# A change to a kernel

A Trainium2 kernel in Tile for eight cores. Each change is traced through the code before it is run; then its result is given, and at the end why.

## The inputs

From the reference program:

~~~python
D_MODEL = 1024
BATCH = 1
SEQ = 512
DEPTH = 2
CTX_LEN = 256
GRID_W = 64
RMS_EPS = 1e-6
D_FF = 4 * D_MODEL
RW_HEADS = 8
RW_HEAD_DIM = 64
RW_WIDTH = RW_HEADS * RW_HEAD_DIM
RW_DECAY_RANK = 64
RW_ICLR_RANK = 64
RW_GATE_RANK = 128
RW_VRES_RANK = 32
RW_GN_EPS = 64e-5
RW_SPLIT = (RW_WIDTH, 2 * RW_WIDTH, 3 * RW_WIDTH,
            3 * RW_WIDTH + RW_DECAY_RANK,
            3 * RW_WIDTH + 2 * RW_DECAY_RANK,
            3 * RW_WIDTH + 2 * RW_DECAY_RANK + RW_ICLR_RANK,
            3 * RW_WIDTH + 2 * RW_DECAY_RANK + 2 * RW_ICLR_RANK)
RW_COLS = 3 * RW_WIDTH + 2 * RW_DECAY_RANK + 2 * RW_ICLR_RANK + RW_GATE_RANK
GLA_HEADS = 4
GLA_DK = 64
GLA_DV = 128
GLA_KW = GLA_HEADS * GLA_DK
GLA_VW = GLA_HEADS * GLA_DV
GLA_QKV_W = 2 * GLA_KW + GLA_VW
GLA_GATE_RANK = 16
GLA_TAU = 16.0
GLA_CHUNK = 64
GLA_SPLIT = (GLA_QKV_W, GLA_QKV_W + GLA_GATE_RANK, GLA_QKV_W + 2 * GLA_GATE_RANK)
GLA_COLS = GLA_QKV_W + 2 * GLA_GATE_RANK + GLA_VW
~~~

The reference program's inputs, by name, type and shape, before any split over the cores:

~~~text
x: bfloat16 [1, 512, 1024]
c: bfloat16 [1, 1024]
ctx: bfloat16 [1, 256, 1024]
c_ctx: bfloat16 [1024]
w_in: bfloat16 [2, 1024, 5536]
rw_mu: bfloat16 [2, 1920]
rw_w0: bfloat16 [2, 2, 512]
rw_w_up: bfloat16 [2, 2, 64, 512]
rw_a0: bfloat16 [2, 2, 512]
rw_a_up: bfloat16 [2, 2, 64, 512]
rw_g_up: bfloat16 [2, 128, 512]
rw_k_k: bfloat16 [2, 512]
rw_k_a: bfloat16 [2, 512]
rw_r_k: bfloat16 [2, 8, 64]
rw_gn_w: bfloat16 [2, 512]
rw_gn_b: bfloat16 [2, 512]
rw_vres_down: bfloat16 [1, 512, 32]
rw_vres_up: bfloat16 [1, 32, 512]
rw_vres_bias: bfloat16 [1, 512]
rw_out: bfloat16 [2, 512, 1024]
gla_conv: bfloat16 [2, 3, 1024]
gla_alpha_up: bfloat16 [2, 2, 16, 256]
gla_alpha_bias: bfloat16 [2, 2, 256]
gla_norm_w: bfloat16 [2, 128]
gla_out: bfloat16 [2, 512, 1024]
merge_out: bfloat16 [2, 1024, 1024]
mlp_w1: bfloat16 [2, 1024, 4096]
mlp_w2: bfloat16 [2, 4096, 1024]
ada_w: bfloat16 [2, 1024, 6144]
ada_b: bfloat16 [2, 6144]
norm_mix_pre: bfloat16 [2, 1024]
norm_mix_post: bfloat16 [2, 1024]
norm_ffn_pre: bfloat16 [2, 1024]
norm_ffn_post: bfloat16 [2, 1024]
~~~

## The kernel

This version passes the check below. Parts that the changes do not touch are left out, as marked.

~~~python
import math
import concourse.bass as bass
import concourse.tile as tile
from concourse import mybir
BF = mybir.dt.bfloat16
F32 = mybir.dt.float32
AF = mybir.ActivationFunctionType
OP = mybir.AluOpType
GROUPS = [list(range(8))]
EIGHT = ("core_a", "core_b", "hbm")
DBG = None
def input_shard_spec():
# ... lines 13 to 38 left out
HALF = (slice(0, 64), slice(64, 128))
LAT = slice(0, 512)
CTX = slice(512, 768)
LO, CO = 2, 516
class Kern:
    def __init__(self, tc, ins, outs):
        self.tc, self.nc, self.ins, self.out = tc, tc.nc, ins, outs[0]
# ... lines 46 to 55 left out
    def p2(self):
        return self.pp.tile([128, 1024], F32, name="p2", tag="p2", bufs=2)
    def p1(self):
        return self.pp.tile([128, 512], F32, name="p1", tag="p1", bufs=4)
    def mm(self, out, lhsT, rhs, start=True, stop=True):
        return self.nc.tensor.matmul(out, lhsT, rhs, start=start, stop=stop)
    def warm(self, n, behind=None):
        ps = self.p1()
# ... lines 64 to 67 left out
    def act(self, out, in_, func=AF.Copy, **kw):
        i = self.nc.scalar.activation(out, in_, func, **kw)
        if func in (AF.Tanh, AF.Ln):
            assert (func == AF.Tanh) == (self.tset == 0)
            self.after(i, self.tload, False)
            self.tops.append(i)
        return i
    def after(self, a, b, sync=True):
        c = mybir.DependencyClass.Sync if sync else mybir.DependencyClass.NoSync
        self.tc.add_manual_dep(a.ins, b.ins.name, mybir.DependencyInfo(c, mybir.DependencyReason.DATA), reason="order")
    tsets = ("exp_and_others", "natural_log_exp_and_others")
    def table(self, t, behind=()):
        i = self.nc.scalar.preload_act_table_set(self.tsets[t])
        for p in list(self.tops) + list(behind):
            self.after(i, p, False)
        self.tset, self.tload, self.tops = t, i, []
# ... lines 84 to 88 left out
    def allgather(self, dst, src, pat):
        with self.tc.collective(replica_groups=GROUPS, shared_outs=[dst], sems=1) as cc:
            n = cc.remote_dma_broadcast_einops(dst, src, remote_sem=cc.sems[0], repeat=pat)
            cc.wait_inc(cc.sems[0], n, acquire=[dst])
    def alltoall(self, dst, src, pat):
        with self.tc.collective(replica_groups=GROUPS, shared_outs=[dst], sems=1) as cc:
            n = cc.remote_dma_broadcast_einops(dst, src, remote_sem=cc.sems[0], rearrange=pat)
            cc.wait_inc(cc.sems[0], n, acquire=[dst])
# ... lines 97 to 99 left out
        self.act(out, in_, AF.Ln, scale=scale, bias=b)
        self.tops.append(self.act(out, out, AF.Exp, scale=-0.5))
# ... lines 102 to 104 left out
    def consts(self):
# ... lines 106 to 112 left out
        self.idb = cp.tile([128, 128], BF, name="idb")
# ... lines 114 to 120 left out
    def consts_late(self):
# ... lines 122 to 142 left out
        self.selgq = cp.tile([128, 2, 64], BF, name="selgq")
        self.selgk = cp.tile([128, 2, 64], BF, name="selgk")
        nc.vector.tensor_scalar(out=self.selgq[:], in0=selr[:], scalar1=0.5 * 64 ** -0.5, scalar2=None, op0=OP.mult)
        nc.vector.tensor_scalar(out=self.selgk[:], in0=selk[:], scalar1=0.5, scalar2=None, op0=OP.mult)
        idv = cp.tile([128, 128], BF, name="idv")
        nc.vector.tensor_copy(out=idv[:], in_=ident[:])
        nc.vector.tensor_scalar(out=idv[64:128, :], in0=ident[64:128, :], scalar1=0.5, scalar2=None, op0=OP.mult)
        self.idv = idv
# ... lines 151 to 162 left out
        self.fb = []
# ... lines 164 to 169 left out
        inc = cp.tile([128, 64], BF, name="inc")
# ... lines 171 to 177 left out
        self.inc, self.stx = inc, stx
        self.incg = cp.tile([128, 64], BF, name="incg")
        self.after(nc.vector.tensor_scalar(out=self.incg[:], in0=inc[:], scalar1=1.0 / 16, scalar2=None, op0=OP.mult), self.scins, False)
# ... lines 181 to 196 left out
        dv = nc.vector
        mDT = cp.tile([128, 64], BF, name="mDT")
        mMG = cp.tile([128, 128], BF, name="mMG")
        self.after(dv.scalar_tensor_tensor(out=mDT[:], in0=stx[:], scalar=-1.0, in1=m16[:], op0=OP.mult, op1=OP.mult), self.scins, False)
        self.after(dv.tensor_copy(out=mMG[:, 0:64], in_=stx[:]), self.scins, False)
        self.after(dv.tensor_copy(out=mMG[:, 64:128], in_=inc[:]), self.scins, False)
# ... lines 203 to 205 left out
        self.after(dv.tensor_tensor(out=mD[:], in0=stt[:], in1=m16[:], op=OP.mult), self.scins, False)
        self.after(dv.tensor_tensor(out=mL2[:], in0=stt[:], in1=m32[:], op=OP.mult), self.scins, False)
        self.after(dv.tensor_tensor(out=mL1[:], in0=mL2[:], in1=mD[:], op=OP.subtract), self.scins, False)
        self.after(dv.tensor_tensor(out=mL2[:], in0=stt[:], in1=mL2[:], op=OP.subtract), self.scins, False)
        self.mDT, self.mMG, self.mD, self.mL1, self.mL2 = mDT, mMG, mD, mL1, mL2
    def vecs_a(self):
        nc, ins = self.nc, self.ins
        cc = self.cp.tile([16, 128], BF, name="cc")
# ... lines 214 to 223 left out
        self.cc, self.vra, self.xr = cc, vr, xr
    def silu_c(self):
        nc = self.nc
        ps = self.pp.tile([128, 2048], BF, name="pt", tag="p2", bufs=2)
# ... lines 228 to 230 left out
        th = self.cp.tile([128, 2, 8], F32, name="cth")
# ... lines 232 to 242 left out
    def vecs_b(self):
        nc, ins, pid = self.nc, self.ins, self.pid
# ... lines 245 to 249 left out
        def dup(nm):
            src = ins[nm]
            src = src[:, 0, :] if len(src.shape) == 3 else src[:, :]
# ... lines 253 to 276 left out
    def layer_consts(self, l):
# ... lines 278 to 291 left out
        pv = self.sp.tile([128, 8], F32, name="pv", tag="pv", bufs=2)
# ... lines 293 to 295 left out
        self.pv = pv
# ... lines 297 to 303 left out
    def load_proj(self, l, gate):
        nc, ins, pid = self.nc, self.ins, self.pid
        w = ins["w_in"]
        hp = pid // 2
        t = self.wp.tile([128, 8, 896], BF, name="wproj")
        nc.gpsimd.memset(t[:, :, 784:832], 0.0)
        nc.gpsimd.memset(t[:, :, 848:896], 0.0)
        def ld(c0, n, col):
            src = w[l, :, bass.ds(col, n)] if not isinstance(col, int) else w[l, :, col:col + n]
# ... lines 313 to 324 left out
        self.wproj = t
    def load_gate(self, l, gate):
        nc, pid, w = self.nc, self.pid, self.ins["w_in"]
        t2 = self.wp.tile([128, 8, 320], BF, name="wgate")
# ... lines 329 to 332 left out
        self.wgate = t2
    def load_small(self, l):
        nc, ins = self.nc, self.ins
# ... lines 336 to 350 left out
        if l == 1:
# ... lines 352 to 354 left out
            vu = self.wp.tile([32, 64], BF, name="wvu")
# ... lines 356 to 358 left out
        nc, ins = self.nc, self.ins
# ... lines 360 to 381 left out
        ps = self.p1()
# ... lines 383 to 407 left out
    def rstd(self, src, n, scale=1.0):
# ... lines 409 to 411 left out
        ps = self.p1()
# ... lines 413 to 417 left out
    def parts(self, n):
# ... lines 419 to 433 left out
    def residual(self, l, x, m, n, gain, scale=1.0):
# ... lines 435 to 445 left out
    def lowrank(self, h):
        ps = self.p1()
        p3 = ps[:].rearrange("p (j f) -> p j f", j=4)
# ... lines 449 to 453 left out
        stage = self.bp.tile([128, 8, 4, 96], BF, name="stage", tag="stage")
        self.allgather(stage[:], lr[:], "R p k f -> S p R k f")
        return stage
    def gather(self, h, n):
        ev = self.bp.tile([128, 8, 8, 96], BF, name="every", tag="every", bufs=2)
# ... lines 459 to 463 left out
    def proj(self, ev, w, c0, m, k_tiles=8, ctx=True):
        ps = self.p2()
# ... lines 466 to 471 left out
    def perm(self, ap, col):
        if col:
            return ap.rearrange("p (r w) -> p w r", w=64)
        return ap.rearrange("p (w r) -> p w r", r=8)
    def seqv(self, ap):
        return ap.rearrange("p (w r) -> p w r", r=8)
    def projmix(self, ev, c0, m, cols, fb, big=False):
        w = self.wproj
        if big:
            pl = self.p2()
            pc = pl[:, 512:1024]
        else:
            pl, pc = self.p1(), self.p1()
        for k in range(8):
            self.mm(pl[0:m, 0:512], w[:, k, c0:c0 + m], ev[:, :, k, 0:64], start=k == 0, stop=k == 7)
        for k in range(8):
            self.mm(pc[0:m, 0:256], w[:, k, c0:c0 + m], ev[:, :, k, 64:96], start=k == 0, stop=k == 7)
        for rows, col in cols:
            i = self.nc.vector.tensor_copy(out=self.seqv(fb[rows, LO:LO + 512]), in_=self.perm(pl[rows, 0:512], col))
            self.act(fb[rows, CO:CO + 256], pc[rows, 0:256])
        return i
    def mix(self, i, fb):
        ps = self.p2()
        for s, o in ((LAT, LO), (CTX, CO - 512)):
            for n, j in enumerate((1, 0, 2)):
                d = self.dg[:, i, 0 if (j == 2 and i < 4) else j, :]
                self.mm(ps[:, s], d, fb[:, s.start + o + j - 1:s.stop + o + j - 1], start=n == 0, stop=n == 2)
        return ps
# ... lines 500 to 503 left out
        return self.sp.tile(shape, dt, name=name, tag="i%d" % i)
    def mm768(self, ps, lhsT, rhs, m=128, po=0):
        for s in (LAT, CTX):
            self.mm(ps[po:po + m, s], lhsT, rhs[:, s])
    def quad(self, n, fn, chunks=range(12)):
        for c in chunks:
            for h in HALF:
                o, a, b = fn(h, c)
                self.mm(o, a, b)
    def logits(self, f, up, bias):
        ps = self.p2()
        for s in (LAT, CTX):
            w = (s.stop - s.start) // 64
            for h in HALF:
                self.mm(ps[h, s].rearrange("p (c n) -> p c n", n=64), self.e0[h, :],
                        self.us[h, bias, :].unsqueeze(1).broadcast_to([64, w, 64]), True, False)
            for c in range(s.start // 64, s.stop // 64):
                for h in HALF:
                    self.mm(ps[h, 64 * c:64 * c + 64], f[h, 64 * c:64 * c + 64], self.us[h, up, :], False, 64 * c + 64 == s.stop)
        return ps
    def cums(self, lw, mask):
        ps = self.p2()
        self.quad(64, lambda h, c: (ps[h, 64 * c:64 * c + 64], lw[h, c, :], mask[h, :]))
        return ps
# ... lines 528 to 535 stand in the diff
    def c3(self, ap):
        return ap.rearrange("p (c t) -> p c t", t=64)
    def layer(self, l, x, hown, ev, stage):
        nc, sp = self.nc, self.sp
        dv, po = nc.vector, nc.gpsimd
        rcol, gcol = (l == 1), (l == 0)
        full = slice(0, 128)
        A0, A1 = HALF
        n = 96 if l == 0 else 64
        pv = self.pv
        fb = self.fb
        def t768(name, tag=None, dt=BF):
            return sp.tile([128, 768], dt, name=name, tag=tag or name)
        def t12(name, tag=None, dt=BF):
            return sp.tile([128, 12, 64], dt, name=name, tag=tag or name)
        vv, f_wd, f_ad, f_rk = t768("vv"), t768("f_wd"), t768("f_ad"), t768("f_rk")
        f_gd, f_gqk, ald = t768("f_gd"), t768("f_gqk"), t768("ald")
        def silu(out, ps, rows):
            th = t768("th", dt=F32)
            self.act(th[rows, :], ps[rows, 0:768], AF.Tanh, scale=0.5)
            dv.scalar_tensor_tensor(out=out[rows, :], in0=th[rows, :], scalar=1.0, in1=ps[rows, 0:768], op0=OP.add, op1=OP.mult)
        def flip(dst, src, neg=False):
            ps = self.p2()
            self.quad(64, lambda h, c: (ps[h, 64 * c:64 * c + 64], src(h, c), self.idb[h, h]))
            self.act(dst, self.c3(ps[:, 0:768]), AF.Copy, scale=-1.0 if neg else 1.0)
# ... lines 561 to 568 left out
        def cat(t):
            return t[:].rearrange("p d c -> p (d c)")
        def sel(w, src):
            ps = self.p2()
            self.mm768(ps, w, src)
            return ps
        QR = sp.tile([128, 12, 2, 64], BF, name="QR")
        Kb, Bb = t12("Kb", "qs"), t12("Bb")
        kr, rd, rkp, kq, kk = t768("kr"), t768("rd"), t768("rkp"), t768("kq"), t768("kk")
        e1, e2, e3 = t768("e1"), t768("e2"), t768("e3")
        kf, ae, tha = t768("kf"), t768("ae"), t768("tha")
        lw = t12("lw")
        self.table(0)
        with self.tc.manual_schedule(engines={mybir.EngineType.PE, mybir.EngineType.Activation, mybir.EngineType.DVE}):
# ... lines 583 to 592 left out
            thw = t768("thw", dt=F32)
# ... lines 594 to 598 left out
            if l == 1:
                vtmp = t768("vtmp", "Bt")
                vf_ = sp.tile([64, 768], F32, name="vvf", tag="UW")
# ... lines 602 to 615 left out
            lam = self.lastv(ps, "lam")
            self.act(e2[:], ps[:, 0:768], AF.Exp)
            dv.tensor_tensor(out=ae[:], in0=ae[:], in1=e3[:], op=OP.mult)
            if l == 1:
# ... lines 620 to 622 left out
                vds = sp.tile([32, 768], BF, name="vds", tag="Kt")
                dv.tensor_copy(out=vds[:], in_=ps[0:32, 0:768])
            ps = sel(cat(self.selk), f_rk)
            dv.tensor_tensor(out=kr[:], in0=ps[:, 0:768], in1=kf[:], op=OP.mult)
            dv.tensor_tensor(out=Kb[:], in0=self.c3(kr[:]), in1=self.c3(e3[:]), op=OP.mult)
            self.table(1, [sqk])
            psq = sel(self.bdo[:], kq)
            kn = t768("kn", "GQ", F32)
            self.rsq(kn[:], psq[:, 0:768], 1.0, 1)
            ps = self.cums(lw, self.stx)
            self.act(e1[:], ps[:, 0:768], AF.Exp)
            ps = sel(cat(self.selr), f_rk)
            self.act(rd[:], ps[:, 0:768])
            dv.tensor_tensor(out=QR[:, :, 1, :], in0=self.c3(ps[:, 0:768]), in1=self.c3(e2[:]), op=OP.mult)
            pk = sel(cat(self.kks), f_rk)
# ... lines 638 to 643 stand in the diff
            po.tensor_copy(out=self.vfirst[:], in_=vv[A0, :])
            self.ada_load(1, gate)
        else:
            vda = self.bp.tile([32, 8, 768], BF, name="vda", tag="every", bufs=2)
            self.allgather(vda[:], vds[:], "R p f -> S p R f")
        self.load_tail(l, gate)
        DT = t12("DT")
# ... lines 651 to 829 stand in the diff
        bv = sp.tile([128, 384], F32, name="bv", tag="thw")
        for i, h in enumerate(HALF):
            self.mm(bon[h, 0:hw], self.rkw[:], rkp[:, hw * i:hw * i + hw])
            self.mm(gg[h, 0:hw], self.gu[:], f_gd[:, hw * i:hw * i + hw])
            po.tensor_copy(out=vh[h, 0:hw], in_=vv[A0, hw * i:hw * i + hw])
        dv.tensor_tensor(out=bv[:, 0:hw], in0=bon[:, 0:hw], in1=vh[:, 0:hw], op=OP.mult)
        dv.tensor_scalar(out=bv[:, 0:hw], in0=bv[:, 0:hw], scalar1=self.gnb, scalar2=None, op0=OP.add)
        self.act(gsb[:, 0:hw], gg[:, 0:hw])
        yr, yg = self.p1(), self.p1()
        groups = {}
        def ymm(ps, c, lhsT, rhs, last=False):
            h = HALF[c // nh]
            key = (ps.name, h.start)
            o = 64 * (c % nh)
            i = self.mm(ps[h, o:o + 64], lhsT, rhs, key not in groups, last)
            grp = groups.setdefault(key, [])
            if grp:
                self.after(i, grp[0], False)
            if last:
                for j in grp[1:]:
# ... lines 850 to 865 stand in the diff
                if col:
                    fn(ysend[rows, :, 0:48], A0, lambda ap: ap[A0, 0:384].rearrange("p (w r) -> p r w", r=8))
                    fn(ysend[rows, :, 48:64], A1, lambda ap: ap[A1, 0:128].rearrange("p (w r) -> p r w", r=8))
                else:
                    fn(ysend[rows, 0:6, 0:64], A0, lambda ap: ap[A0, 0:384].rearrange("p (r w) -> p r w", w=64))
                    fn(ysend[rows, 6:8, 0:64], A1, lambda ap: ap[A1, 0:128].rearrange("p (r w) -> p r w", w=64))
                fn(ysend[rows, :, 64:96], A1, lambda ap: ap[A1, 128:384].rearrange("p (r w) -> p r w", w=32))
            else:
                for i, h in enumerate(HALF):
                    if col:
# ... lines 876 to 881 stand in the diff
        self.mm(yc[:, 0:hw], self.cen[:], yb[:, 0:hw])
        ysq = sp.tile([128, 384], BF, name="ysq", tag="e1")
        self.act(ysq[:, 0:hw], yc[:, 0:hw], AF.Square)
        var = self.p1()
        self.mm(var[:, 0:hw], self.om[:], ysq[:, 0:hw])
        rv = sp.tile([128, 384], F32, name="rv", tag="th")
        self.rsq(rv[:, 0:hw], var[:, 0:hw], 1.0, 2)
        yn = sp.tile([128, 384], F32, name="yn", tag="GQ")
        ym = sp.tile([128, 384], BF, name="ym", tag="ge2")
        dv.tensor_tensor(out=yn[:, 0:hw], in0=yc[:, 0:hw], in1=rv[:, 0:hw], op=OP.mult)
        dv.scalar_tensor_tensor(out=ym[:, 0:hw], in0=yn[:, 0:hw], scalar=self.gnw, in1=bv[:, 0:hw], op0=OP.mult, op1=OP.add)
        put(A1, gcol, lambda o, h, s: self.act(o, s(yg)))
        put(A0, rcol, lambda o, h, s: dv.tensor_tensor(out=o, in0=s(gsb), in1=s(ym), op=OP.mult))
        if l == 0:
            self.ada(1)
            self.load_proj(1, gate)
# ... lines 898 to 903 stand in the diff
        A1 = slice(64, 128)
        pv = self.pv
        tg = gm[:].rearrange("p r k f -> p (r k) f")
        sq = sp.tile([128, 8, 96], BF, name="sq", tag="sq")
        self.act(sq[:, :, 0:n], ya[:, :, 0:n], AF.Square)
        ps = self.p1()
        p3 = ps[:].rearrange("p (r f) -> p r f", f=128)
        for g in range(4):
            self.mm(p3[:, g, 0:n], self.og[:], sq[:, 2 * g, 0:n], True, False)
# ... lines 913 to 918 stand in the diff
        yg = sp.tile([128, 8, 96], BF, name="yg", tag="qs")
        y4 = yg[A1, :, :].rearrange("p (g j) f -> p g j f", j=2)
        for j in range(2):
            nc.vector.scalar_tensor_tensor(out=y4[:, :, j, 0:n], in0=t4[:, :, j, 0:n], scalar=pv[A1, 5 + j:6 + j],
                                           in1=rg[A1, :, 0:n], op0=OP.mult, op1=OP.mult)
        pa = self.p2()
        pb = self.p2()
        pa3 = pa[:].rearrange("p (r f) -> p r f", f=128)
        pb3 = pb[:].rearrange("p (r f) -> p r f", f=128)
        for j in range(8):
            for r in range(8):
                self.mm(pa3[:, j, 0:n], self.wo[0:64, r, 128 * j:128 * j + 128], ya[0:64, r, 0:n], start=r == 0, stop=r == 7)
        for j in range(8):
            for r in range(8):
                self.mm(pb3[:, j, 0:n], self.wo[A1, r, 128 * j:128 * j + 128], yg[A1, r, 0:n], start=r == 0, stop=r == 7)
# ... lines 934 to 950 left out
        ev = self.gather(h2, n)
# ... lines 952 to 960 left out
        for j in range(8):
            ps = self.p2()
            for s in ([LAT, CTX] if ctx else [LAT]):
                for k in range(4):
                    self.mm(ps[:, s], self.w2[:, k, 128 * j:128 * j + 128], hid[k][:, s], start=k == 0, stop=k == 3)
# ... lines 966 to 969 left out
        recv = self.bp.tile([128, 8, 8, 96], BF, name="mrecv", tag="every", bufs=2)
        if ctx:
            self.alltoall(recv[:].rearrange("p r k f -> p r (k f)"), send[:].rearrange("p r k f -> p r (k f)"), "R p S f -> S p R f")
        else:
            self.alltoall(recv[:, :, :, 0:n], send[:, :, :, 0:n], "R p S k f -> S p R k f")
        pf = self.p2()
        pf3 = pf[:].rearrange("p (r f) -> p r f", f=128)
        for q in range(2):
            for r in range(8):
                self.mm(pf3[:, 4 * q:4 * q + 4, 0:n], self.idb[:], recv[:, r, 4 * q:4 * q + 4, 0:n], start=r == 0, stop=r == 7)
# ... lines 980 to 986 stand in the diff
        def nt(name, tag=None):
            return sp.tile(shp, BF, name=name, tag=tags[tag or name])
        def bc(m, k=12):
            return m.unsqueeze(1).broadcast_to([128, k, 64])
        D, L1, L2, TT = nt("D"), nt("L1"), nt("L2"), nt("TT0")
        nc.vector.tensor_tensor(out=D[:], in0=X[:], in1=bc(self.mD[:]), op=OP.mult)
        nc.gpsimd.tensor_tensor(out=L1[:], in0=X[:], in1=bc(self.mL1[:]), op=OP.mult)
        nc.gpsimd.tensor_tensor(out=L2[:], in0=X[:], in1=bc(self.mL2[:]), op=OP.mult)
        nc.vector.tensor_tensor(out=TT[:], in0=DT[:], in1=bc(self.ids[:]), op=OP.add)
        def prod(out, lhsT, rhs, eng, add=None):
            for g in (0, 6):
                ps = self.p1()
                for i in range(g, g + 6):
                    for h in HALF:
                        r = self.idb[h, h] if rhs is None else rhs[h, i, 0:64]
                        self.mm(ps[h, 64 * (i - g):64 * (i - g) + 64], lhsT[h, i, 0:64], r)
                p3 = self.c3(ps[:, 0:384])
                o = out[:, g:g + 6, :]
                if add is not None:
                    nc.vector.tensor_tensor(out=o, in0=p3, in1=add[:, g:g + 6, 0:64], op=OP.add)
                elif eng == "a":
# ... lines 1008 to 1013 stand in the diff
        P4 = prod(nt("P4"), P2T, P2, "a")
        T1 = prod(nt("TT1"), P2, TT, "v", add=TT)
        P4T = prod(nt("P4T"), P2, P2T, "a")
        T2 = prod(nt("TT2", "TT0"), P4, T1, "v", add=T1)
        P8 = prod(nt("P8", "P2"), P4T, P4, "a")
        T3 = prod(nt("TT3", "TT1"), P8, T2, "v", add=T2)
        T = prod(nt("Ta", "P2T"), T3, None, "a")
        Y = prod(nt("Ya", "P4"), L1, T3, "v")
        T4 = prod(nt("TT4", "TT0"), T, Y, "v", add=T3)
        T = prod(nt("Tb", "P4T"), T4, None, "a")
        Y = prod(nt("Yb", "P2"), L2, T4, "v")
        return prod(nt("TT5", "TT1"), T, Y, "v", add=T4)
    def body(self):
# ... lines 1027 to 1038 left out
        ps = self.pp.tile([128, 16, 128], BF, name="pxt", tag="p2", bufs=2)
# ... lines 1040 to 1047 left out
        ev = self.gather(h, 96)
        stage = self.lowrank(h)
        self.load_small(0)
        self.vecs_t()
        for l in range(2):
            self.layer_consts(l)
            if l == 1:
                h = self.modulate(l, x, 96, 0, 1)
                ev = self.gather(h, 96)
                stage = self.lowrank(h)
                self.load_small(1)
            self.layer(l, x, h, ev, stage)
        ps = self.p2()
# ... lines 1061 to 1068 left out
~~~

## The check

Each version is built for the chip and then run in the instruction-level simulator with its race detector on. The run must end, and the outputs must be finite and agree with the reference within bounds. A version can fail by a data race, a semaphore race, a deadlock, NaN or inf, wrong values, a read of memory that it has not written, or a refusal by the build. The simulator fills memory that was never written with NaN and refuses most reads of bytes that still belong to an earlier tile. Tile gives a tile its slot at its first write; tiles of one tag take their slots in the order in which the code first writes them, while other ready work may be reordered; a deadlock over slots is found when the kernel is built.

## Change 1, to the kernel above

~~~diff
--- before.py
+++ after.py
@@ -528,8 +528,9 @@
     def lastv(self, ps, name):
         lam = self.sp.tile([128, 12], F32, name=name)
         v = self.c3(ps[:, 0:768])
-        self.act(lam[0:64, :].unsqueeze(2), v[0:64, :, 63:64], AF.Exp)
-        self.act(lam[64:128, :].unsqueeze(2), v[64:128, :, 0:1], AF.Exp)
+        self.act(lam[0:64, 0:4].unsqueeze(2), v[0:64, 8:12, 63:64], AF.Exp)
+        self.act(lam[0:64, 4:12].unsqueeze(2), v[0:64, 0:8, 63:64], AF.Exp)
+        self.act(lam[64:128, :].unsqueeze(2), v[64:128, ::-1, 0:1], AF.Exp)
         return lam
     FW = [8, 9, 10, 11, 0, 1, 2, 3, 4, 5, 6, 7]
     BW = [11, 10, 9, 8, 7, 6, 5, 4, 3, 2, 1, 0]
@@ -638,6 +639,7 @@
             dv.tensor_tensor(out=kk[:], in0=pk[:, 0:768], in1=kn[:], op=OP.mult)
             dv.tensor_tensor(out=Bb[:], in0=self.c3(kk[:]), in1=self.c3(ae[:]), op=OP.mult)
             dv.tensor_tensor(out=QR[:, :, 0, :], in0=self.c3(kk[:]), in1=self.c3(e1[:]), op=OP.mult)
+        po.tensor_tensor(out=rkp[:], in0=rd[:], in1=kr[:], op=OP.mult)
         if l == 0:
             self.load_gate(0, gate)
             self.vfirst = self.cp.tile([64, 768], BF, name="vfirst")
@@ -651,179 +653,256 @@
         HT = t12("HT")
         MG = sp.tile([128, 12, 128], BF, name="MG")
         X = t12("X", "lw")
+        V = sp.tile([128, 12, 128], BF, name="V")
+        ZQ = sp.tile([128, 12, 2, 64], BF, name="ZQ")
+        Bt, Kt = t12("Bt"), t12("Kt")
+        lg = t12("lg")
+        ge2, ge3 = t768("ge2"), t768("ge3", "th2")
+        st = {}
         def bc(m, k):
             return m[:].unsqueeze(1).broadcast_to([128, k, m.shape[1]])
         def qr(h, c):
             return QR[h, c, :, :].rearrange("p a t -> p (a t)")
-        ps = self.p2()
-        self.quad(64, lambda h, c: (ps[h, 64 * c:64 * c + 64], QR[h, c, 0, :], Bb[h, c, :]))
-        self.act(X[:], self.c3(ps[:, 0:768]))
-        for g in range(0, 12, 4):
-            ps = self.p1()
-            self.quad(128, lambda h, c: (ps[h, 128 * (c - g):128 * (c - g) + 128], Bb[h, c, :], qr(h, c)), range(g, g + 4))
-            p3 = ps[:].rearrange("p (c t) -> p c t", c=4)
-            dv.tensor_tensor(out=DT[:, g:g + 4, :], in0=p3[:, :, 0:64], in1=bc(self.mDT, 4), op=OP.mult)
-            self.act(HT[:, g:g + 4, :], p3[:, :, 64:128], AF.Copy, scale=-1.0)
-        TT = self.inverse(X, DT)
-        po.tensor_tensor(out=HT[:], in0=HT[:], in1=bc(self.inc, 12), op=OP.mult)
-        V = sp.tile([128, 12, 128], BF, name="V")
-        def values():
-            for a, z in ((0, 8), (8, 12)):
+        def copy(eng, out, in_):
+            if eng == "a":
+                self.act(out, in_)
+            else:
+                dv.tensor_copy(out=out, in_=in_)
+        def four(name, g, lhsT, rhs):
+            ps = st[name] = self.p1()
+            self.quad(128, lambda h, c: (ps[h, 128 * (c - g):128 * (c - g) + 128], lhsT(h, c), rhs(h, c)), range(g, g + 4))
+        def v_mm(g):
+            four("v", g, lambda h, c: vv[:, 64 * c:64 * c + 64], lambda h, c: self.idv[:])
+        def v_ev(g, eng):
+            copy(eng, V[:, g:g + 4, :], st["v"][:].rearrange("p (c t) -> p c t", c=4))
+        def m_mm(g):
+            four("m", g, lambda h, c: Kb[h, c, :], qr)
+        def m_ev(g, eng):
+            copy(eng, MG[:, g:g + 4, :], st["m"][:].rearrange("p (c t) -> p c t", c=4))
+            po.tensor_tensor(out=MG[:, g:g + 4, :], in0=MG[:, g:g + 4, :], in1=bc(self.mMG, 4), op=OP.mult)
+        def f_mm(src):
+            ps = st["f"] = self.p2()
+            self.quad(64, lambda h, c: (ps[h, 64 * c:64 * c + 64], src(h, c), self.idb[h, h]))
+        def f_ev(dst, eng, neg=False):
+            p3 = self.c3(st["f"][:, 0:768])
+            if neg:
+                self.act(dst, p3, AF.Copy, scale=-1.0)
+            else:
+                copy(eng, dst, p3)
+        def inner():
+            four_mm, four_ev = (v_mm, v_ev) if l == 0 else (m_mm, m_ev)
+            gps = self.logits(ald, 1, 3)
+            yield
+            l2 = t768("l2", "GQ", F32)
+            self.act(l2[:], gps[:, 0:768], AF.Abs)
+            self.act(l2[:], l2[:], AF.Exp, scale=-1.0)
+            four_mm(0)
+            yield
+            self.act(l2[:], l2[:], AF.Ln, bias=1.0)
+            four_ev(0, "v")
+            four_mm(4)
+            yield
+            dv.scalar_tensor_tensor(out=lg[:].rearrange("p c t -> p (c t)"), in0=gps[:, 0:768], scalar=0.0, in1=l2[:], op0=OP.min, op1=OP.subtract)
+            four_ev(4, "a")
+            four_mm(8)
+            yield
+            four_ev(8, "a")
+            self.table(0)
+            w = self.wproj
+            ps = self.p2()
+            def pq(o, f, ks):
+                for k in ks:
+                    self.mm(ps[:, o], w[:, k, 640:768], ev[:, :, k, f], start=k == 0, stop=k == 7)
+            pq(LAT, slice(0, 64), range(0, 4))
+            yield
+            pq(LAT, slice(0, 64), range(4, 8))
+            yield
+            pq(CTX, slice(64, 96), range(8))
+            yield
+            dv.tensor_copy(out=self.seqv(fb[5][:, LO:LO + 512]), in_=self.perm(ps[:, 0:512], gcol))
+            self.act(fb[5][:, CO:CO + 256], ps[:, 512:768])
+            pc = self.cums(lg, self.incg)
+            yield
+            self.act(ge3[:], pc[:, 0:768], AF.Exp, scale=-1.0)
+            p5 = self.mix(5, fb[5])
+            yield
+            th = t768("th", dt=F32)
+            self.act(th[:], p5[:, 0:768], AF.Tanh, scale=0.5)
+            self.act(ge2[:], pc[:, 0:768], AF.Exp)
+            st["glam"] = self.lastv(pc, "glam")
+            if l == 0:
+                m_mm(0)
+                yield
+                dv.scalar_tensor_tensor(out=f_gqk[:], in0=th[:], scalar=1.0, in1=p5[:, 0:768], op0=OP.add, op1=OP.mult)
+                m_ev(0, "a")
+                m_mm(4)
+                yield
+                m_ev(4, "a")
+                m_mm(8)
+                yield
+                m_ev(8, "a")
+                f_mm(lambda h, c: QR[h, c, 0, :])
+                yield
+            else:
+                f_mm(lambda h, c: QR[h, c, 0, :])
+                yield
+                dv.scalar_tensor_tensor(out=f_gqk[:], in0=th[:], scalar=1.0, in1=p5[:, 0:768], op0=OP.add, op1=OP.mult)
+            f_ev(ZQ[:, :, 1, :], "a")
+            f_mm(lambda h, c: Bb[h, c, :])
+            yield
+            f_ev(Bt[:], "a", True)
+            f_mm(lambda h, c: Kb[h, c, :])
+            yield
+            f_ev(Kt[:], "v")
+            if l == 1:
                 ps = self.p2()
-                self.quad(128, lambda h, c: (ps[h, 128 * (c - a):128 * (c - a) + 128], vv[:, 64 * c:64 * c + 64], self.idv[:]), range(a, z))
-                self.act(V[:, a:z, :], ps[:, 0:128 * (z - a)].rearrange("p (c t) -> p c t", t=128))
-        if l == 0:
-            values()
-        gps = self.logits(ald, 1, 3)
-        lg = t12("lg")
-        l2 = t768("l2", "GQ", F32)
-        self.act(l2[:], gps[:, 0:768], AF.Abs)
-        self.act(l2[:], l2[:], AF.Exp, scale=-1.0)
-        self.act(l2[:], l2[:], AF.Ln, bias=1.0)
-        dv.scalar_tensor_tensor(out=lg[:].rearrange("p c t -> p (c t)"), in0=gps[:, 0:768], scalar=0.0, in1=l2[:], op0=OP.min, op1=OP.subtract)
-        self.table(0)
-        if l == 1:
+                for s in (LAT, CTX):
+                    for r in range(8):
+                        self.mm(ps[0:64, s], self.vu[:], vda[:, r, s], start=r == 0, stop=r == 7)
+                yield
+                tv = sp.tile([64, 768], BF, name="tv", tag="rd")
+                dvt = sp.tile([64, 768], F32, name="dv", tag="GQ")
+                vfr = self.vfirst
+                dv.tensor_tensor(out=self.seqv(dvt[:, 0:512]), in0=self.perm(vfr[:, 0:512], rcol), in1=self.seqv(vf_[:, 0:512]), op=OP.subtract)
+                dv.tensor_tensor(out=dvt[:, 512:768], in0=vfr[:, 512:768], in1=vf_[:, 512:768], op=OP.subtract)
+                self.act(tv[:], ps[0:64, 0:768], AF.Tanh, scale=0.5, bias=pv[0:64, 4:5])
+                dv.scalar_tensor_tensor(out=dvt[:], in0=tv[:], scalar=1.0, in1=dvt[:], op0=OP.add, op1=OP.mult)
+                dv.scalar_tensor_tensor(out=vv[A0, :], in0=dvt[:], scalar=0.5, in1=vf_[:], op0=OP.mult, op1=OP.add)
+                yield
+                for g in (0, 4, 8):
+                    v_mm(g)
+                    v_ev(g, "va"[g // 4 % 2])
+        def gla():
+            glam, KV = st["glam"], st["KV"]
+            for i in range(10):
+                dv.scalar_tensor_tensor(out=KV[:, i + 1, :], in0=KV[:, i, :], scalar=glam[:, i:i + 1], in1=KV[:, i + 1, :], op0=OP.mult, op1=OP.add)
+                yield
+        def outer():
+            qs, ki = t12("qs", "kr"), t12("ki")
+            kt, SC = t12("kt", "e2"), t12("SC")
+            KV = t12("KV", "GQ", F32)
+            st.update(qs=qs, SC=SC, KV=KV)
+            ps = sel(cat(self.selgk), f_gqk)
+            yield
+            dv.tensor_tensor(out=ki[:], in0=self.c3(ps[:, 0:768]), in1=self.c3(ge3[:]), op=OP.mult)
+            ps = sel(cat(self.selgq), f_gqk)
+            yield
+            dv.tensor_tensor(out=qs[:], in0=self.c3(ps[:, 0:768]), in1=self.c3(ge2[:]), op=OP.mult)
+            f_mm(lambda h, c: ki[h, c, :])
+            yield
+            f_ev(kt[:], "a")
+            ps = self.mix(3, fb[3])
+            yield
+            thd = t768("thb")
+            self.act(thd[:], ps[:, 0:768], AF.Tanh, scale=0.5)
+            po.tensor_scalar(out=f_gd[:], in0=thd[:], scalar1=0.5, scalar2=0.5, op0=OP.mult, op1=OP.add)
             ps = self.p2()
-            for s in (LAT, CTX):
-                for r in range(8):
-                    self.mm(ps[0:64, s], self.vu[:], vda[:, r, s], start=r == 0, stop=r == 7)
-            tv = sp.tile([64, 768], BF, name="tv", tag="Bt")
-            self.act(tv[:], ps[0:64, 0:768], AF.Tanh, scale=0.5, bias=pv[0:64, 4:5])
-            dvt = sp.tile([64, 768], F32, name="dv", tag="th")
-            vfr = self.vfirst
-            dv.tensor_tensor(out=self.seqv(dvt[:, 0:512]), in0=self.perm(vfr[:, 0:512], rcol), in1=self.seqv(vf_[:, 0:512]), op=OP.subtract)
-            dv.tensor_tensor(out=dvt[:, 512:768], in0=vfr[:, 512:768], in1=vf_[:, 512:768], op=OP.subtract)
-            dv.scalar_tensor_tensor(out=dvt[:], in0=tv[:], scalar=1.0, in1=dvt[:], op0=OP.add, op1=OP.mult)
-            dv.scalar_tensor_tensor(out=vv[A0, :], in0=dvt[:], scalar=0.5, in1=vf_[:], op0=OP.mult, op1=OP.add)
-            values()
-        ZQ = sp.tile([128, 12, 2, 64], BF, name="ZQ")
-        Bt, Kt = t12("Bt"), t12("Kt")
-        flip(ZQ[:, :, 1, :], lambda h, c: QR[h, c, 0, :])
-        flip(Bt[:], lambda h, c: Bb[h, c, :], True)
-        flip(Kt[:], lambda h, c: Kb[h, c, :])
-        for a, z in ((0, 8), (8, 12)):
+            for i in range(12):
+                for h, c in ((A0, self.FW[i]), (A1, self.BW[i])):
+                    self.mm(ps[h, 64 * i:64 * i + 64], kt[h, c, :], V[h, c, 64:128])
+            yield
+            self.act(KV[:], self.c3(ps[:, 0:768]))
+            st["gla"] = gla()
             ps = self.p2()
-            self.quad(128, lambda h, c: (ps[h, 128 * (c - a):128 * (c - a) + 128], Kb[h, c, :], qr(h, c)), range(a, z))
-            self.act(MG[:, a:z, :], ps[:, 0:128 * (z - a)].rearrange("p (c t) -> p c t", t=128))
-            po.tensor_tensor(out=MG[:, a:z, :], in0=MG[:, a:z, :], in1=bc(self.mMG, z - a), op=OP.mult)
-        self.projmix(ev, 640, 128, [(full, gcol)], fb[5], True)
-        silu(f_gqk, self.mix(5, fb[5]), full)
-        ps = self.cums(lg, self.incg)
-        ge2, ge3 = t768("ge2"), t768("ge3", "th2")
-        self.act(ge2[:], ps[:, 0:768], AF.Exp)
-        self.act(ge3[:], ps[:, 0:768], AF.Exp, scale=-1.0)
-        glam = sp.tile([128, 12], F32, name="glam")
-        g3 = self.c3(ps[:, 0:768])
-        self.act(glam[A0, 0:4].unsqueeze(2), g3[A0, 8:12, 63:64], AF.Exp)
-        self.act(glam[A0, 4:12].unsqueeze(2), g3[A0, 0:8, 63:64], AF.Exp)
-        self.act(glam[A1, :].unsqueeze(2), g3[A1, ::-1, 0:1], AF.Exp)
-        thd = t768("thb")
-        self.act(thd[:], self.mix(3, fb[3])[:, 0:768], AF.Tanh, scale=0.5)
-        dv.tensor_scalar(out=f_gd[:], in0=thd[:], scalar1=0.5, scalar2=0.5, op0=OP.mult, op1=OP.add)
-        ps = self.p2()
-        self.mm768(ps, self.selgq[:].rearrange("p d c -> p (d c)"), f_gqk)
-        qs = t12("qs")
-        dv.tensor_tensor(out=qs[:], in0=self.c3(ps[:, 0:768]), in1=self.c3(ge2[:]), op=OP.mult)
-        ps = self.p2()
-        self.mm768(ps, self.selgk[:].rearrange("p d c -> p (d c)"), f_gqk)
-        ki = t12("ki")
-        dv.tensor_tensor(out=ki[:], in0=self.c3(ps[:, 0:768]), in1=self.c3(ge3[:]), op=OP.mult)
-        ps = self.p2()
-        self.quad(64, lambda h, c: (ps[h, 64 * c:64 * c + 64], MG[h, c, 0:64], V[h, c, 0:64]))
-        dv.tensor_copy(out=ZQ[:, :, 0, :], in_=self.c3(ps[:, 0:768]))
-        UW = sp.tile([128, 12, 128], BF, name="UW")
-        for g in range(0, 12, 4):
-            ps = self.p1()
-            self.quad(128, lambda h, c: (ps[h, 128 * (c - g):128 * (c - g) + 128], TT[h, c, :], ZQ[h, c, :, :].rearrange("p a t -> p (a t)")), range(g, g + 4))
-            p3 = ps[:].rearrange("p (c t) -> p c t", c=4)
-            if g == 4:
-                dv.tensor_copy(out=UW[:, g:g + 4, :], in_=p3)
-            else:
-                self.act(UW[:, g:g + 4, :], p3)
-        Pm, Qb = t12("Pm", "lw"), t12("Qb", "f_wd")
-        ps = self.p2()
-        for s in (LAT, CTX):
-            w = (s.stop - s.start) // 64
-            for h in HALF:
-                self.mm(ps[h, s].rearrange("p (c n) -> p c n", n=64), self.idb[h, h],
-                        self.idb[h, h].unsqueeze(1).broadcast_to([64, w, 64]), True, False)
-            for c in range(s.start // 64, s.stop // 64):
+            self.quad(64, lambda h, c: (ps[h, 64 * c:64 * c + 64], ki[h, c, :], qs[h, c, :]))
+            yield
+            self.act(SC[:], self.c3(ps[:, 0:768]))
+            po.tensor_tensor(out=SC[:], in0=SC[:], in1=bc(self.inc, 12), op=OP.mult)
+            gs2 = st["gs2"] = sp.tile([128, 8, 96], BF, name="gsend2", tag="Kt")
+            po.memset(gs2[A0, :, :], 0.0)
+            pg = self.p2()
+            for s in ([LAT, CTX] if l == 0 else [LAT]):
+                f = slice(0, 64) if s is LAT else slice(64, 96)
+                for k in range(8):
+                    self.mm(pg[A1, s], self.wgate[:, k, 256:320], ev[:, :, k, f], start=k == 0, stop=k == 7)
+                    if k % 2:
+                        yield
+                p3 = pg[A1, s].rearrange("p (s f) -> p s f", s=8)
+                tg = sp.tile([128, 512], F32, name="thg", tag="thw")
+                t3 = tg[A1, 0:s.stop - s.start].rearrange("p (s f) -> p s f", s=8)
+                self.act(t3, p3, AF.Tanh, scale=0.5)
+                dv.scalar_tensor_tensor(out=gs2[A1, :, f], in0=t3, scalar=1.0, in1=p3, op0=OP.add, op1=OP.mult)
+        inn, out_ = inner(), outer()
+        with self.tc.manual_schedule(engines={mybir.EngineType.PE, mybir.EngineType.Activation, mybir.EngineType.DVE}):
+            ps = self.p2()
+            self.quad(64, lambda h, c: (ps[h, 64 * c:64 * c + 64], QR[h, c, 0, :], Bb[h, c, :]))
+            self.act(X[:], self.c3(ps[:, 0:768]))
+            for g in range(0, 12, 4):
+                ps = self.p1()
+                self.quad(128, lambda h, c: (ps[h, 128 * (c - g):128 * (c - g) + 128], Bb[h, c, :], qr(h, c)), range(g, g + 4))
+                p3 = ps[:].rearrange("p (c t) -> p c t", c=4)
+                dv.tensor_tensor(out=DT[:, g:g + 4, :], in0=p3[:, :, 0:64], in1=bc(self.mDT, 4), op=OP.mult)
+                self.act(HT[:, g:g + 4, :], p3[:, :, 64:128], AF.Copy, scale=-1.0)
+            TT = self.inverse(X, DT, lambda: next(inn, None))
+            po.tensor_tensor(out=HT[:], in0=HT[:], in1=bc(self.inc, 12), op=OP.mult)
+            for _ in inn:
+                pass
+            for g, e in ((0, "v"), (6, "a")):
+                ps = self.p1()
+                self.quad(64, lambda h, c: (ps[h, 64 * (c - g):64 * (c - g) + 64], MG[h, c, 0:64], V[h, c, 0:64]), range(g, g + 6))
+                copy(e, ZQ[:, g:g + 6, 0, :], self.c3(ps[:, 0:384]))
+            next(out_)
+            UW = sp.tile([128, 12, 128], BF, name="UW")
+            for g, e in ((0, "a"), (4, "v"), (8, "a")):
+                ps = self.p1()
+                self.quad(128, lambda h, c: (ps[h, 128 * (c - g):128 * (c - g) + 128], TT[h, c, :], ZQ[h, c, :, :].rearrange("p a t -> p (a t)")), range(g, g + 4))
+                copy(e, UW[:, g:g + 4, :], ps[:].rearrange("p (c t) -> p c t", c=4))
+            next(out_)
+            Pm, Qb = t12("Pm", "lw"), t12("Qb", "f_wd")
+            for s in (slice(0, 384), slice(384, 768)):
+                a, z = s.start // 64, s.stop // 64
+                ps = self.p1()
                 for h in HALF:
-                    self.mm(ps[h, 64 * c:64 * c + 64], UW[h, c, 64:128], Bt[h, c, :], False, 64 * c + 64 == s.stop)
-        self.act(Pm[:], self.c3(ps[:, 0:768]))
-        ps = self.p2()
-        for c in range(12):
-            for h in HALF:
-                self.mm(ps[h, 64 * c:64 * c + 64], Kt[h, c, :], V[h, c, 0:64], True, False)
-                self.mm(ps[h, 64 * c:64 * c + 64], Bt[h, c, :], UW[h, c, 0:64], False, True)
-        dv.tensor_copy(out=Qb[:], in_=self.c3(ps[:, 0:768]))
-        St = t12("St", "kf")
-        po.memset(St[A0, 8, :], 0.0)
-        po.memset(St[A1, 11, :], 0.0)
-        for i in range(11):
-            for h, order in ((A0, self.FW), (A1, self.BW)):
-                a, bb = order[i], order[i + 1]
+                    self.mm(ps[h, 0:384].rearrange("p (c n) -> p c n", n=64), self.idb[h, h],
+                            self.idb[h, h].unsqueeze(1).broadcast_to([64, 6, 64]), True, False)
+                for c in range(a, z):
+                    for h in HALF:
+                        self.mm(ps[h, 64 * (c - a):64 * (c - a) + 64], UW[h, c, 64:128], Bt[h, c, :], False, c + 1 == z)
+                self.act(Pm[:, a:z, :], self.c3(ps[:, 0:384]))
                 ps = self.p1()
-                self.mm(ps[h, 0:64], self.idb[h, h], Qb[h, a, :], True, False)
-                self.mm(ps[h, 0:64], Pm[h, a, :], St[h, a, :], False, True)
-                if h is A0:
-                    dv.tensor_scalar(out=St[h, bb, :], in0=ps[h, 0:64], scalar1=lam[h, a:a + 1], scalar2=None, op0=OP.mult)
-                else:
-                    self.act(St[h, bb, :], ps[h, 0:64], AF.Copy, scale=lam[h, a:a + 1])
-        Rp = t12("Rp", "tha")
-        ps = self.p2()
-        self.quad(64, lambda h, c: (ps[h, 64 * c:64 * c + 64], UW[h, c, 64:128], HT[h, c, :]))
-        dv.tensor_tensor(out=Rp[:], in0=self.c3(ps[:, 0:768]), in1=QR[:, :, 1, :], op=OP.add)
-        gs = self.bp.tile([128, 8, 2, 96], BF, name="gsend", tag="stage")
-        gs2 = sp.tile([128, 8, 96], BF, name="gsend2", tag="SC")
-        po.memset(gs2[A0, :, :], 0.0)
-        parts = [LAT, CTX] if l == 0 else [LAT]
-        for j in (2, 0, 1):
-            rows, w = (A1, slice(256, 320)) if j == 2 else (full, slice(128 * j, 128 * j + 128))
-            pg = self.p2()
-            for s in parts:
-                f = slice(0, 64) if s is LAT else slice(64, 96)
-                pgv = pg[rows, s]
-                for k in range(8):
-                    self.mm(pgv, self.wgate[:, k, w], ev[:, :, k, f], start=k == 0, stop=k == 7)
-                p3 = pgv.rearrange("p (s f) -> p s f", s=8)
-                o = gs2[rows, :, f] if j == 2 else gs[:, :, j, f]
-                if j == 2:
-                    tg = sp.tile([128, 512], F32, name="thg", tag="thw")
-                    t3 = tg[rows, 0:s.stop - s.start].rearrange("p (s f) -> p s f", s=8)
-                    self.act(t3, p3, AF.Tanh, scale=0.5)
-                    dv.scalar_tensor_tensor(out=o, in0=t3, scalar=1.0, in1=p3, op0=OP.add, op1=OP.mult)
-                else:
-                    self.act(o, p3, AF.Tanh, scale=0.5)
+                for c in range(a, z):
+                    for h in HALF:
+                        o = ps[h, 64 * (c - a):64 * (c - a) + 64]
+                        self.mm(o, Kt[h, c, :], V[h, c, 0:64], True, False)
+                        self.mm(o, Bt[h, c, :], UW[h, c, 0:64], False, True)
+                dv.tensor_copy(out=Qb[:, a:z, :], in_=self.c3(ps[:, 0:384]))
+            next(out_)
+            St = t12("St", "kf")
+            po.memset(St[:, 0, :], 0.0)
+            def steps(i):
+                return ((A0, self.FW[i]), (A1, self.BW[i]))
+            def seed(i):
+                ps = self.p1()
+                for h, c in steps(i):
+                    self.mm(ps[h, 0:64], self.idb[h, h], Qb[h, c, :], True, False)
+                return ps
+            nxt = seed(0)
+            for i in range(11):
+                ps = nxt
+                for h, c in steps(i):
+                    self.mm(ps[h, 0:64], Pm[h, c, :], St[h, i, :], False, True)
+                dv.tensor_scalar(out=St[:, i + 1, :], in0=ps[:, 0:64], scalar1=lam[:, i:i + 1], scalar2=None, op0=OP.mult)
+                if i < 10:
+                    nxt = seed(i + 1)
+                next(st.get("gla", iter(())), None)
+                next(out_, None)
+                if i == 2:
+                    Rp = t12("Rp", "tha")
+                    pr = self.p2()
+                    self.quad(64, lambda h, c: (pr[h, 64 * c:64 * c + 64], UW[h, c, 64:128], HT[h, c, :]))
+                    dv.tensor_tensor(out=Rp[:], in0=self.c3(pr[:, 0:768]), in1=QR[:, :, 1, :], op=OP.add)
+            for _ in out_:
+                next(st["gla"], None)
+            for _ in st["gla"]:
+                pass
         self.table(1)
-        kt = t12("kt", "e2")
-        flip(kt[:], lambda h, c: ki[h, c, :])
-        SC = t12("SC")
-        ps = self.p2()
-        self.quad(64, lambda h, c: (ps[h, 64 * c:64 * c + 64], ki[h, c, :], qs[h, c, :]))
-        dv.tensor_tensor(out=SC[:], in0=self.c3(ps[:, 0:768]), in1=bc(self.inc, 12), op=OP.mult)
-        GQ, Gs = t12("GQ", dt=F32), t12("Gs", dt=F32)
-        ps = self.p2()
-        for i in range(12):
-            for h, c in ((A0, self.FW[i]), (A1, self.BW[i])):
-                self.mm(ps[h, 64 * i:64 * i + 64], kt[h, c, :], V[h, c, 64:128])
-        dv.tensor_tensor(out=GQ[:], in0=self.c3(ps[:, 0:768]), in1=glam[:].unsqueeze(2).broadcast_to([128, 12, 64]), op=OP.mult)
-        po.memset(Gs[:, 0, :], 0.0)
-        for i in range(11):
-            dv.scalar_tensor_tensor(out=Gs[:, i + 1, :], in0=Gs[:, i, :], scalar=glam[:, i:i + 1], in1=GQ[:, i, :], op0=OP.mult, op1=OP.add)
+        glam, KV, qs, SC, gs2 = (st[k] for k in ("glam", "KV", "qs", "SC", "gs2"))
         Gb = t12("Gb", "lg")
-        po.tensor_copy(out=Gb[A0, 8:12, :], in_=Gs[A0, 0:4, :])
-        po.tensor_copy(out=Gb[A0, 0:8, :], in_=Gs[A0, 4:12, :])
-        po.tensor_copy(out=Gb[A1, :, :], in_=Gs[A1, ::-1, :])
-        gm = sp.tile([128, 8, 2, 96], BF, name="gm")
+        dv.tensor_tensor(out=Gb[:, 1:12, :], in0=KV[:, 0:11, :], in1=glam[:, 0:11].unsqueeze(2).broadcast_to([128, 11, 64]), op=OP.mult)
         gg_ = sp.tile([128, 8, 96], BF, name="gg_")
-        with self.tc.collective(replica_groups=GROUPS, shared_outs=[gm[:, :, :, 0:n], gg_[:, :, 0:n]], sems=1) as cc:
-            w = cc.remote_dma_broadcast_einops(gm[:, :, :, 0:n], gs[:, :, :, 0:n], remote_sem=cc.sems[0], rearrange="R p S k f -> S p R k f")
-            w += cc.remote_dma_broadcast_einops(gg_[:, :, 0:n], gs2[:, :, 0:n], remote_sem=cc.sems[0], rearrange="R p S f -> S p R f")
-            cc.wait_inc(cc.sems[0], w, acquire=[gm[:, :, :, 0:n], gg_[:, :, 0:n]])
+        self.alltoall(gg_[:, :, 0:n], gs2[:, :, 0:n], "R p S f -> S p R f")
         nh = 6 if l == 0 else 4
         hw = 64 * nh
-        dv.tensor_tensor(out=rkp[:], in0=rd[:], in1=kr[:], op=OP.mult)
         bon, gg = self.p1(), self.p1()
         vh = sp.tile([128, 384], BF, name="vh", tag="kk")
         gsb = sp.tile([128, 384], BF, name="gsb", tag="ae")
@@ -850,16 +929,20 @@
                     self.after(i, j, False)
             grp.append(i)
         ends = (nh - 1, 2 * nh - 1)
+        def past(c):
+            return [(h, o.index(c)) for h, o in ((A0, self.FW), (A1, self.BW)) if o.index(c)]
         for c in range(2 * nh):
             ymm(yr, c, V[:, c, 0:64], MG[:, c, 64:128])
         for c in range(2 * nh):
             ymm(yr, c, UW[:, c, 0:64], HT[:, c, :])
         for c in range(2 * nh):
-            ymm(yr, c, St[:, c, :], Rp[:, c, :], c in ends)
+            for h, i in past(c):
+                ymm(yr, c, St[h, i, :], Rp[h, c, :], c in ends and h is past(c)[-1][0])
         for c in range(2 * nh):
             ymm(yg, c, V[:, c, 64:128], SC[:, c, :])
         for c in range(2 * nh):
-            ymm(yg, c, Gb[:, c, :], qs[:, c, :], c in ends)
+            for h, i in past(c):
+                ymm(yg, c, Gb[h, i, :], qs[h, c, :], c in ends and h is past(c)[-1][0])
         ysend = sp.tile([128, 8, 96], BF, name="ysend", tag="f_ad")
         def put(rows, col, fn):
             if l == 0:
@@ -876,6 +959,14 @@
                         fn(ysend[rows, :, 32 * i:32 * i + 32], h, lambda ap, h=h: ap[h, 0:256].rearrange("p (w r) -> p r w", r=8))
                     else:
                         fn(ysend[rows, 4 * i:4 * i + 4, 0:64], h, lambda ap, h=h: ap[h, 0:256].rearrange("p (r w) -> p r w", w=64))
+        gs = self.bp.tile([128, 8, 2, 96], BF, name="gsend", tag="stage")
+        for j in range(2):
+            pg = self.p2()
+            for s in ([LAT, CTX] if l == 0 else [LAT]):
+                f = slice(0, 64) if s is LAT else slice(64, 96)
+                for k in range(8):
+                    self.mm(pg[:, s], self.wgate[:, k, 128 * j:128 * j + 128], ev[:, :, k, f], start=k == 0, stop=k == 7)
+                self.act(gs[:, :, j, f], pg[:, s].rearrange("p (s f) -> p s f", s=8))
         yb = sp.tile([128, 384], BF, name="yb", tag="Bb")
         dv.tensor_copy(out=yb[:, 0:hw], in_=yr[:, 0:hw])
         yc = self.p1()
@@ -898,6 +989,8 @@
             self.load_gate(1, gate)
         ya = sp.tile([128, 8, 96], BF, name="ya", tag="ki")
         self.alltoall(ya[:, :, 0:n], ysend[:, :, 0:n], "R p S f -> S p R f")
+        gm = sp.tile([128, 8, 2, 96], BF, name="gm")
+        self.alltoall(gm[:, :, :, 0:n], gs[:, :, :, 0:n], "R p S k f -> S p R k f")
         self.tail(l, x, gm, gg_, ya, n)
     def tail(self, l, x, gm, sg, ya, n):
         nc, sp = self.nc, self.sp
@@ -913,6 +1006,9 @@
             self.mm(p3[:, g, 0:n], self.og[:], sq[:, 2 * g + 1, 0:n], False, True)
         rg = sp.tile([128, 4, 96], F32, name="rg", tag="ZQ")
         self.rsq(rg[A1, :, 0:n], p3[A1, 0:4, 0:n], 1.0 / 128, 0)
+        self.table(0)
+        self.act(tg[:, :, 0:n], tg[:, :, 0:n], AF.Tanh, scale=0.5)
+        self.table(1)
         t = sp.tile([128, 8, 96], F32, name="tm", tag=("Gs", "QR")[self.alt()])
         nc.vector.tensor_tensor(out=t[A1, :, 0:n], in0=ya[A1, :, 0:n], in1=sg[A1, :, 0:n], op=OP.mult)
         t4 = t[A1, :, :].rearrange("p (g j) f -> p g j f", j=2)
@@ -980,7 +1076,7 @@
         self.residual(l, x, pf3[:, :, 0:n], n, 5)
         if l == 0:
             self.dbg("xl0", x[:])
-    def inverse(self, X, DT):
+    def inverse(self, X, DT, slot):
         nc, sp = self.nc, self.sp
         shp = [128, 12, 64]
         tags = {'D': 'f_wd', 'L1': 'tha', 'L2': 'kf', 'TT0': 'f_ad', 'P2': 'kq', 'P2T': 'ae', 'P4': 'e1', 'TT1': 'kk', 'P4T': 'e3'}
@@ -1008,6 +1104,7 @@
                     self.act(o, p3)
                 else:
                     nc.vector.tensor_copy(out=o, in_=p3)
+            slot()
             return out
         P2 = prod(nt("P2"), DT, D, "a")
         P2T = prod(nt("P2T"), D, DT, "v")
~~~

### Trace

1. Hunks in order.
   - `lastv`: `lam` is reordered to scan order.
   - `rkp` moves to GpSimd.
   - The layer body is rebuilt as generators `inner` and `outer` inside a manual schedule. `St` and `KV` are indexed by step, and PSUM uses p1 and p2.
   - `ymm` calls for `St` and `Gb` are split by half.
   - `gs` is made late and copied without tanh. `gm` gets its own alltoall, and the tanh moves to `tail`.
   - `inverse` gains `slot`.

2. Is `lam` in scan order? `lam[0:64, 0:4]` takes chunks 8..11 and `4:12` takes 0..7, which is FW. `v[64:128, ::-1, 0:1]` gives 11..0, which is BW. Step i=0 uses FW 8 and BW 11 with `lam[:, 0:1]`. Step 10 uses FW 6 and BW 1, and writes `St[:, 11]`. Row 0 is set by `po.memset(St[:, 0, :], 0.0)`. Every row is written before its read.

3. Is the GLA recurrence the same? The old form was Gs[i+1] = g[i]·Gs[i] + g[i]·kv[i]. The new form keeps K[i] = kv[i] + Gs[i], so K[i+1] = g[i]·K[i] + kv[i+1] for i=0..9, ending at K[10]. Then `Gb[:, 1:12]` = `KV[:, 0:11]`·`glam[:, 0:11]`. `Gb[:, 0]` is never written, but `past` drops index 0 through `if o.index(c)`, so it is never read.

4. PSUM slots, p2 with two. `gps` is held until the `lg` operation, and the `pq` tile is first written after it. `pq` is copied out before `cums`, which leaves `pc` and `p5` live. On l=1, `f_mm` comes after the last read of `pc` (`lastv`), with only `p5` still live; that makes two. In the scan, `outer` gives the KV matmuls at i=1 and the SC matmuls at i=2. The KV evacuation precedes `pr`, leaving SC and `pr`. From i=3 the SC evacuation precedes `pg`. No third live tile appears.

5. p1 with four. A pending `v` or `m` tile plus a product's two tiles makes three. Evacuations of the product come earlier in program order than `four_ev`. In the scan, `ps` and `nxt` make two. Afterwards `bon, gg, yr, yg` make four; `yc` comes after the reads of `bon` and `gg`. No slot cycle is visible.

6. SBUF tags.
   - GQ runs kn, l2, dv (l=1), KV, yn, and each last read precedes the next first write.
   - `tv` takes rd after `rkp` reads it on GpSimd; `qs` takes kr after the same reader. GpSimd needs nothing later for that operation.
   - `gsend2` takes Kt at i=3, after the Qb matmuls.
   - `kt` takes e2 after QR column 1. `UW` follows `vf_`, whose last read is the `vv` write in `inner`.
   - `Gb` follows `lg`, read by `cums`.
   - How the left-out lines use `vtmp` cannot be seen.

7. Activation tables. The `Ln` of `l2` precedes `self.table(0)`, and the tanhs of `th`, `tv`, `thd` and `thg` follow it. `self.table(1)` comes after the generators drain. In `tail`, table 0 follows the `rsq`, the tanh runs, then table 1 returns. The assertion in `act` holds on these lines.

8. Operands. GpSimd gets `rd`, `kr`, `MG`, `SC`, `thd` and `gs2`, all in SBUF. The DVE two-tensor operations have one PSUM input each. `copy` into `ZQ` has a matching shape, six chunks by 64.

9. Accumulation groups. The Pm half-bank starts with one identity matmul per half over 384 columns, then adds. The Qb chunks are closed pairs; a later start clears bits, not data. `seed(i)` opens both halves in different quadrants and another p1 bank. These give the intended sums.

10. Now `ymm(yr, c, St[h, i, :], Rp[h, c, :], ...)`. Before, `St[:, c, :]` contracted over 128 partitions in one matmul. Now K=64, with the row position taken from `h` and the output from `HALF[c // nh]`. At l=0, c=0: `past(0)` gives A0 with index 4 and A1 with index 11. The first matmul reads rows 0..63 and writes `yr[0:64, 0:64]`; the next reads rows 64..127 and writes the very same `yr[0:64, 0:64]`. That is tile (0,0) then tile (64,0), the same bank and quadrants.

11. Does anything order the two? Both are TensorE instructions, so only queue order stands between them. The Trainium skill's PSUM page says different row tiles cannot access one PSUM bank at the same time, that software must synchronise them, and that the measured result in one bank and quadrant is a collision error or silently wrong sums. Its TensorE page says matmuls of distinct row groups run concurrently, starting about 4 ns apart. Tile gives such a pair queue order only. The `after(i, grp[0], False)` edge is NoSync, and for `last` the edges are NoSync too.

12. Could another line close it? The `quad` calls also use two row positions in one bank, but row and column go together: `ps[h]` with `lhsT[h]`, so the quadrants differ. `tail` crosses row position and a full output, and there `pa` and `pb` are separate p2 tiles for `wo[0:64]` and `wo[A1]`. The new calls have no such separation. A middle trip, c=6 (output A1): A0 index 10 and A1 index 5, both to `yr[64:128, 0:64]`. The last, c=11: A0 only, since BW index is 0, but it follows c=10, whose final matmul is A1 into the same bank and quadrants. The `Gb` loop repeats this in `yg`. No gap on the PE is forced between the pairs.

13. Remaining places. `last` uses `h is past(c)[-1][0]`: c=5 ends on A1, c=11 on A0, so each group closes once. `gs` is written fully for both j before its alltoall, and `gm` is read in `tail` after acquire.

14. Weighing. Arithmetic, slots, tags and tables close on the printed lines. The fault that stands is the crossing row tiles in `yr` and then `yg`, met in layer 0 on every schedule that issues the pair together. The doubt is whether the check models two TensorE row tiles as colliding. The forecast is a race by PSUM bank conflict.

Verdict before the run: it fails with a data race (chance of passing: 36 in 100).

### Result

The version failed with a data race.

~~~text
concourse.bass_interp.WorkerRaceCondition: Worker process crashed during simulation: 1 (exit code 1), 2 (exit code 1), 3 (exit code 1), 4 (exit code 1), 5 (exit code 1), 6 (exit code 1), 7 (exit code 1), 8 (exit code 1)
Worker 1 raised bass_rust.PsumBankConflict: PSUM bank conflict (core 0): PE WRITE(p1_1839) and the earlier PE WRITE(p1_1839) both use PSUM bank 4, partitions 0-31, and nothing orders them: the earlier instruction is PE instruction #2312 and engine PE is only synchronized with PE instructions through #2256. PSUM collision: two Tensor Engine matmuls from different row tiles (stationary operands at SBUF partitions 0 and 64, tiling mode 64x64) write the same PSUM bank quadrant (partitions 0-63 and 0-63) without ordering. The PE array runs different row tiles of one tiling mode concurrently; on trn [cut]
Prior Instruction I-1865 :  PE Matmult out=[dt.float32@p1_1839_set:[[512, 64], [1, 64]]] in=[dt.bfloat16@Rp_1707_set:[[768, 64], [1, 64]], dt.bfloat16@St_1622_set+256:[[768, 64], [1, 64]]] start_tensor_calc=False stop_tensor_calc=False tile_size=(64, 64) tile_position=(0, 0) ldweights=False  layer=timed_kernel
Current Instruction I-1866 :  PE Matmult out=[dt.float32@p1_1839_set:[[512, 64], [1, 64]]] in=[dt.bfloat16@Rp_1707_set+49152:[[768, 64], [1, 64]], dt.bfloat16@St_1622_set+49856:[[768, 64], [1, 64]]] start_tensor_calc=False stop_tensor_calc=False tile_size=(64, 64) tile_position=(64, 0) ldweights=False  layer=timed_kernel
Prior Instruction Traceback:
File "kernel.py", line 38, in kernel
Kern(tc, ins, outs).run()
File "kernel.py", line 55, in run
self.body()
File "kernel.py", line 1156, in body
self.layer(l, x, h, ev, stage)
File "kernel.py", line 940, in layer
ymm(yr, c, St[h, i, :], Rp
~~~

## Trying a fix

Steps 10 and 11 found this fault. PE writes I-1865, `tile_position=(0, 0)`, and I-1866, `tile_position=(64, 0)`, are the two `St[h, i, :]` matmuls of c=0, `St` steps 4 and 11, both into `p1_1839`, bank 4. The `Gb` loop repeats it in `yg`; restoring chunk order permits one 128-row matmul each.

~~~diff
--- before.py
+++ after.py
@@ -898,6 +898,15 @@
         self.table(1)
         glam, KV, qs, SC, gs2 = (st[k] for k in ("glam", "KV", "qs", "SC", "gs2"))
-        Gb = t12("Gb", "lg")
-        dv.tensor_tensor(out=Gb[:, 1:12, :], in0=KV[:, 0:11, :], in1=glam[:, 0:11].unsqueeze(2).broadcast_to([128, 11, 64]), op=OP.mult)
+        def unscan(dst, src):
+            po.tensor_copy(out=dst[A0, 8:12, :], in_=src[A0, 0:4, :])
+            po.tensor_copy(out=dst[A0, 0:8, :], in_=src[A0, 4:12, :])
+            po.tensor_copy(out=dst[A1, :, :], in_=src[A1, ::-1, :])
+        Sb = t12("Sb", "lw")
+        unscan(Sb, St)
+        Go = t12("Go", "lg")
+        po.memset(Go[:, 0, :], 0.0)
+        dv.tensor_tensor(out=Go[:, 1:12, :], in0=KV[:, 0:11, :], in1=glam[:, 0:11].unsqueeze(2).broadcast_to([128, 11, 64]), op=OP.mult)
+        Gb = t12("Gb", "f_wd")
+        unscan(Gb, Go)
         gg_ = sp.tile([128, 8, 96], BF, name="gg_")
         self.alltoall(gg_[:, :, 0:n], gs2[:, :, 0:n], "R p S f -> S p R f")
@@ -930,6 +939,4 @@
             grp.append(i)
         ends = (nh - 1, 2 * nh - 1)
-        def past(c):
-            return [(h, o.index(c)) for h, o in ((A0, self.FW), (A1, self.BW)) if o.index(c)]
         for c in range(2 * nh):
             ymm(yr, c, V[:, c, 0:64], MG[:, c, 64:128])
@@ -937,11 +944,9 @@
             ymm(yr, c, UW[:, c, 0:64], HT[:, c, :])
         for c in range(2 * nh):
-            for h, i in past(c):
-                ymm(yr, c, St[h, i, :], Rp[h, c, :], c in ends and h is past(c)[-1][0])
+            ymm(yr, c, Sb[:, c, :], Rp[:, c, :], c in ends)
         for c in range(2 * nh):
             ymm(yg, c, V[:, c, 64:128], SC[:, c, :])
         for c in range(2 * nh):
-            for h, i in past(c):
-                ymm(yg, c, Gb[h, i, :], qs[h, c, :], c in ends and h is past(c)[-1][0])
+            ymm(yg, c, Gb[:, c, :], qs[:, c, :], c in ends)
         ysend = sp.tile([128, 8, 96], BF, name="ysend", tag="f_ad")
         def put(rows, col, fn):
~~~

All `ymm` calls now contract over 128 rows, so no two row tiles meet in `yr` or `yg`. Step 0 of `St` and `Go` is zero and supplies chunks 8 and 11. `Sb` takes `lw` after `Pm`, and `Gb` takes `f_wd` after `Qb`; both are last read in the scan, so no tag is added. The risk is a second fault in the rebuilt, interleaved body, which the run had not finished checking. Chance of passing: 66 in 100.

The patched version passed the check.

The pass bears out the cause and the forecast; the patched version was not run on a chip. The patch cures the fault: neither loop has half-row matmuls left. The scans stay in step order. Given up are the direct reads of `St` and scan-ordered `Gb` and the skipping of zero chunks; six GpSimd copies now stand before the matmuls. The `yg` half was never run alone. No printed line shows another place to mend.

## Why change 1 failed

The Trainium skill's PSUM page has the rule: different row tiles may not write one PSUM bank and quadrant at the same time, and software must keep them apart. TensorE queue order does not. Before the change, `St[:, c, :]` contracted all 128 rows in one matmul, so there was no second row tile.

The same fault is to be expected on a chip: the page measured error 1004 for such writes at four or more fp32 columns, and these have 64.

The trace in hindsight. The forecast was right, by the real cause. Steps 10 and 11 decided it, and both hold. Recounted, c=6 gives 10 and 5, and c=11 only A0.

Step 12 is false where it says of the `quad` calls "`ps[h]` with `lhsT[h]`": `v_mm` passes `vv[:, 64 * c:64 * c + 64]`, all 128 rows, so it has one row position. The conclusion there holds. Step 8 is too strong where it gives the DVE two-tensor operations "one PSUM input each": the `dvt` operations, the `KV` scan and `Gb`, for instance, read only SBUF. At most one is what the rule asks, and that holds.

Step 14's doubt, whether the check models two TensorE row tiles as colliding, is settled: it does. Step 6 left `vtmp` open on left-out lines. No second fault was named, and the patched version's pass showed none.

